# A change to a kernel

A Trainium2 kernel in Tile. Each change is traced through the code before it is run; then its result is given, and at the end why.

## The inputs

From the reference program:

~~~python
D_MODEL = 1024
BATCH = 1
SEQ = 512
DEPTH = 2
ATTN_HEADS_PER_GROUP = 8
ATTN_HEAD_DIM = 128
ATTN_WINDOWS = (128, 512, 2048)
ATTN_DILATIONS = (1, 4, 16)
N_ATTN_GROUPS = 3
ATTN_BLOCK = 128
ROPE_THETA = 500000.0
ROPE_DIM = ATTN_HEAD_DIM // 4
ATTN_QKV_WIDTH = N_ATTN_GROUPS * 3 * ATTN_HEADS_PER_GROUP * ATTN_HEAD_DIM
ATTN_OUT_WIDTH = ATTN_HEADS_PER_GROUP * ATTN_HEAD_DIM
SSM_EXPAND = 2
SSM_D_INNER = SSM_EXPAND * D_MODEL
SSM_HEAD_DIM = 64
SSM_HEADS = SSM_D_INNER // SSM_HEAD_DIM
SSM_STATE = 128
SSM_GROUPS = 8
SSM_CONV = 4
SSM_CHUNK = 128
SSM_CONV_DIM = SSM_D_INNER + 2 * SSM_GROUPS * SSM_STATE
SSM_IN_WIDTH = SSM_D_INNER + SSM_CONV_DIM + SSM_HEADS
D_FF = 2816
FFN_CONV = 3
NORM_EPS = 1e-5
kernel_name = "hybrid_dilated_attn_mamba2_convffn"
_drawn_inputs = setup_inputs
def setup_inputs(seed: int = 0) -> dict:
    key = jax.random.key(seed)
    ks = jax.random.split(key, 20)
    n_attn = (DEPTH + 1) // 2
    n_ssm = DEPTH // 2
    f32 = jnp.float32
    def nrm(k, shape, scale):
        return jax.random.normal(k, shape, dtype=f32) * scale
    u = jax.random.uniform(ks[7], (n_ssm, SSM_HEADS), dtype=f32)
    dt0 = jnp.exp(u * (math.log(0.1) - math.log(0.001)) + math.log(0.001))
    dt0 = jnp.maximum(dt0, 1e-4)
    dt_bias = dt0 + jnp.log(-jnp.expm1(-dt0))
    a_log = jnp.log(jax.random.uniform(ks[8], (n_ssm, SSM_HEADS), dtype=f32, minval=1.0, maxval=16.0))
    return {
        "x": nrm(ks[0], (BATCH, SEQ, D_MODEL), 1.0),
        "mix_norm_w": 1.0 + nrm(ks[1], (DEPTH, D_MODEL), 0.02),
        "attn_w_qkv": nrm(ks[2], (n_attn, D_MODEL, ATTN_QKV_WIDTH), D_MODEL ** -0.5),
        "attn_w_o": nrm(ks[3], (n_attn, ATTN_OUT_WIDTH, D_MODEL), ATTN_OUT_WIDTH ** -0.5),
        "ssm_w_in": nrm(ks[4], (n_ssm, D_MODEL, SSM_IN_WIDTH), D_MODEL ** -0.5),
        "ssm_conv_w": nrm(ks[5], (n_ssm, SSM_CONV, SSM_CONV_DIM), SSM_CONV ** -0.5),
        "ssm_conv_b": nrm(ks[6], (n_ssm, SSM_CONV_DIM), 0.01),
        "ssm_dt_bias": dt_bias,
        "ssm_a_log": a_log,
        "ssm_d": 1.0 + nrm(ks[9], (n_ssm, SSM_HEADS), 0.1),
        "ssm_norm_w": 1.0 + nrm(ks[10], (n_ssm, SSM_D_INNER), 0.02),
        "ssm_w_out": nrm(ks[11], (n_ssm, SSM_D_INNER, D_MODEL), SSM_D_INNER ** -0.5),
        "ffn_norm_w": 1.0 + nrm(ks[12], (DEPTH, D_MODEL), 0.02),
        "ffn_w_up": nrm(ks[13], (DEPTH, D_MODEL, 2 * D_FF), D_MODEL ** -0.5),
        "ffn_conv_w": nrm(ks[14], (DEPTH, FFN_CONV, 2 * D_FF), FFN_CONV ** -0.5),
        "ffn_conv_b": nrm(ks[15], (DEPTH, 2 * D_FF), 0.01),
        "ffn_w_down": nrm(ks[16], (DEPTH, D_FF, D_MODEL), D_FF ** -0.5),
        "final_norm_w": 1.0 + nrm(ks[17], (D_MODEL,), 0.02),
    }
def setup_inputs(seed=0):
    import zlib
    import numpy as np
    out = dict(_drawn_inputs(seed))
    spreads = {}
    factors = {'ssm_conv_b': 5.482, 'ssm_norm_w': 4.131, 'ffn_conv_b': 5.106, 'final_norm_w': 2.876}
    for name, (base, spread) in spreads.items():
        noise = np.random.default_rng([zlib.crc32(name.encode()), seed]).standard_normal(out[name].shape)
        drawn = base * np.exp(spread * noise) if base else spread * noise
        out[name] = __import__('jax').numpy.asarray(drawn.astype(out[name].dtype))
    for name, factor in factors.items():
        out[name] = (out[name] * factor).astype(out[name].dtype)
    return out
~~~

## The kernel

This version passes the check below.

~~~python
import math
from contextlib import ExitStack
import numpy as np
import concourse.bass as bass
import concourse.tile as tile
from concourse import mybir
from concourse._compat import with_exitstack
F32 = mybir.dt.float32
F32R = mybir.dt.float32r
AF = mybir.ActivationFunctionType
ALU = mybir.AluOpType
P = 128
S = 512
D = 1024
KD = D // P
DFF = 2816
NFF = DFF // P
NH = 8
NG = 3
DIL = 4
HD = 128
ROPE = 32
THETA = 500000.0
NSH = 32
NSG = 8
NCH = S // P
EPS = 1e-5
NEG = -1e30
FF_PARTS = ((0, 8), (8, 8), (16, 6))
C_MIX = 0
C_FFN = C_MIX + 2 * KD
C_FIN = C_FFN + 2 * KD
C_GN = C_FIN + KD
C_SCW = C_GN + 16
C_SCB = C_SCW + 32 * 4
C_FCW = C_SCB + 32
C_FCB = C_FCW + 2 * 44 * 3
C_DSK = C_FCB + 2 * 44
C_DTB = C_DSK + 16
C_ALG = C_DTB + NSH
C_END = C_ALG + NSH
SWAP = [(i + 16) % 32 for i in range(32)]
@with_exitstack
def trunk(ctx: ExitStack, tc: tile.TileContext, A, out):
    nc = tc.nc
    V, SC, G, T = nc.vector, nc.scalar, nc.gpsimd, nc.tensor
    dma = nc.sync.dma_start
    cp = ctx.enter_context(tc.tile_pool(name="cp", bufs=1))
    wr = ctx.enter_context(tc.tile_pool(name="wr", bufs=3))
    wh = ctx.enter_context(tc.tile_pool(name="wh", bufs=5))
    k2 = ctx.enter_context(tc.tile_pool(name="k2", bufs=2))
    sm = ctx.enter_context(tc.tile_pool(name="sm", bufs=4))
    ps = ctx.enter_context(tc.tile_pool(name="ps", bufs=3, space=bass.MemoryType.PSUM))
    att = tc.tile_pool(name="att", bufs=2)
    s3 = att.__enter__()
    def mm_bank(name):
        return ps.tile([P, 512], F32, tag="mm", name=name, bufs=3)
    def aux_bank(name):
        return ps.tile([P, 512], F32, tag="aux", name=name, bufs=3)
    def side_bank(name):
        return ps.tile([P, 512], F32, tag="side", name=name, bufs=2)
    def t2(name, tag, bufs, pool=k2, dtype=F32):
        return pool.tile([P, 512], dtype, tag=tag, name=name, bufs=bufs)
    def high_low(name):
        return t2(f"{name}h", "hl", 16, dtype=F32R), t2(f"{name}l", "hl", 16, dtype=F32R)
    par = cp.tile([P, C_END], F32, tag="par", name="par")
    ident = cp.tile([P, P], F32, tag="ident", name="ident")
    tri = cp.tile([P, P], F32, tag="tri", name="tri")
    ones = cp.tile([P, P], F32, tag="ones", name="ones")
    mhalf = cp.tile([P, 4], F32, tag="mhalf", name="mhalf")
    rcol = cp.tile([P, 4], F32, tag="rcol", name="rcol")
    xh = [cp.tile([P, S], F32R, tag=f"xh{k}", name=f"xh{k}") for k in range(KD)]
    xl = [cp.tile([P, S], F32R, tag=f"xl{k}", name=f"xl{k}") for k in range(KD)]
    rbc = cp.tile([P, S], F32, tag="rbc", name="rbc")
    cp.tile([P, 48], F32, tag="gap", name="gap")
    k2.tile([P, 16], F32, tag="gap2", name="gap2", bufs=1)
    dma(par[:, :C_FFN], A["par"][:, :C_FFN])
    V.memset(ones, 1.0)
    V.memset(mhalf, -0.5)
    SC.copy(rcol, mhalf)
    def col(c):
        return par[:, c : c + 1]
    def load_unit(src, name, n=1024, pieces=1, low=V, at=0):
        raw = wr.tile([P, 1024], F32, tag="raw", name=f"raw_{name}")
        hi, lo = (wh.tile([P, 1088], F32R, tag=t, name=f"{t}_{name}")[:, at : at + 1024] for t in ("hi", "lo"))
        for i in range(pieces):
            s = slice(i * n // pieces, (i + 1) * n // pieces)
            dma(raw[:, s], src[:, s])
            if i < pieces - 1:
                V.tensor_copy(hi[:, s], raw[:, s])
            else:
                SC.copy(hi[:, s], raw[:, s])
            low.tensor_tensor(lo[:, s], raw[:, s], hi.bitcast(F32)[:, s], op=ALU.subtract)
        return hi, lo
    def in_turns(ap):
        return ap.rearrange("p (a b f) -> p b a f", b=4, f=4)
    def long_product(dst, w, x, first, last):
        T.matmul(in_turns(dst), w, in_turns(x), start=first, stop=last)
    def mm3(dst, hi, lo, at, rh, rl, first, last):
        w_h = hi[:, at * P : (at + 1) * P]
        w_l = lo[:, at * P : (at + 1) * P]
        long_product(dst, w_h, rh, first, False)
        long_product(dst, w_h, rl, False, False)
        long_product(dst, w_l, rh, False, last)
    early = {}
    def project(src, name, low=V):
        if name in early:
            return early.pop(name)
        hi, lo = load_unit(src, name, low=low)
        t = mm_bank(name)
        for k in range(KD):
            mm3(t, hi, lo, k, xh[k], xl[k], k == 0, k == KD - 1)
        return t
    def norm_and_project(ssum, srcs):
        units = [(load_unit(src, name), mm_bank(name), name) for src, name in srcs]
        def part(i, ks):
            (hi, lo), t, _ = units[i]
            for k in ks:
                mm3(t, hi, lo, k, xh[k], xl[k], k == 0, k == KD - 1)
        with tc.manual_schedule(engines={mybir.EngineType.PE}):
            part(0, range(KD - 1))
            part(1, range(KD - 1))
            part(0, [KD - 1])
            part(1, [KD - 1])
            inv_rms(ssum, D, rcol)
            part(2, range(5))
            p = along_free(rcol, "rb")
            SC.copy(rbc, p)
            part(2, range(5, KD))
        for _, t, name in units:
            early[name] = t
    def prep(k, src, c_w, ssum):
        split(k, src, c_w)
        square(k, src, ssum)
    def split(k, src, c_w):
        SC.activation(xh[k], src, AF.Copy, scale=col(c_w + k))
        V.scalar_tensor_tensor(
            xl[k], src, col(c_w + k), xh[k].bitcast(F32), op0=ALU.mult, op1=ALU.subtract
        )
    def square(k, src, ssum, add=G):
        if k == 0:
            SC.activation(ssum, src, AF.Square)
        else:
            sq = t2("sq", "sq", 2)[:, : src.shape[-1]]
            SC.activation(sq, src, AF.Square)
            add.tensor_tensor(ssum, ssum, sq, op=ALU.add)
    def inv_rms(ssum, n, r, more=None):
        p = aux_bank("ss")
        cn = r.shape[-1]
        parts = [ssum] if more is None else [ssum, more]
        for i, part in enumerate(parts):
            for j in range(cn):
                T.matmul(
                    p[:, j : j + 1], part[:, j * P : (j + 1) * P], ones[:, 0:1], start=i == 0 and j == 0,
                    stop=i == len(parts) - 1 and j == cn - 1, skip_group_check=True,
                )
        ms = sm.tile([P, 4], F32, tag="ms", name="ms")
        V.tensor_scalar(ms[:, :cn], p[:, 0:cn], 1.0 / n, EPS, op0=ALU.mult, op1=ALU.add)
        G.tensor_tensor(r, ms[:, :cn], mhalf[:, :cn], op=ALU.pow)
    def along_free(r, name):
        p = aux_bank(name)
        for j in range(r.shape[-1]):
            T.matmul(
                p[:, j * P : (j + 1) * P], r[:, j : j + 1].to_broadcast([P, P]), ident,
                start=True, stop=True,
            )
        return p
    def down(n, load, ms, operand, kn, done, width=512, depth=1):
        held = []
        def finish():
            m, p, hi, lo, at = held.pop(0)
            mm3(p, hi, lo, at + kn - 1, *operand(kn - 1), kn == 1, True)
            done(m, p)
        for m in ms:
            hi, lo, at = load(m)
            p = mm_bank(f"{n}{m}")[:, :width]
            for c in range(kn - 1):
                mm3(p, hi, lo, at + c, *operand(c), c == 0, False)
            if len(held) == depth:
                finish()
            held.append((m, p, hi, lo, at))
        while held:
            finish()
    vt = {}
    def v_steps(g, half, pieces=1):
        state = {}
        n = f"v{g}{half}"
        def load(u):
            if u not in state:
                state[u] = load_unit(A["wv"][((g - 1) * 2 + half) * 4 + u], f"{n}{u}", pieces=pieces, at=32)
            return state[u]
        def step(u):
            if u == 0:
                state["p"] = [mm_bank(f"{n}{j}") for j in range(3)] + [aux_bank(f"{n}3")]
            hi, lo = load(u)
            for j in range(4):
                js = slice(j * P, (j + 1) * P)
                for b in range(2):
                    k = 2 * u + b
                    bs = slice(b * 512, (b + 1) * 512)
                    p = state["p"][j]
                    long_product(p, xh[k][:, js], hi[:, bs], k == 0, False)
                    long_product(p, xl[k][:, js], hi[:, bs], False, False)
                    long_product(p, xh[k][:, js], lo[:, bs], False, k == KD - 1)
            if u == 3:
                tiles = []
                for j in range(4):
                    v = t2(f"{n}_{j}", "v", 12, s3)
                    SC.activation(v, state["p"][j], AF.Copy, scale=rcol[:, j : j + 1])
                    tiles.append(v)
                vt[g, half] = tiles
        return load, [lambda u=u: step(u) for u in range(4)]
    ssum = t2("ssum", "ssum", 2)
    xps = []
    load, first = v_steps(1, 0, 2)
    warm = side_bank("warm")
    for _ in range(8):
        T.matmul(warm[:, 0:P], ones, ones, start=True, stop=True)
    with tc.manual_schedule(engines={mybir.EngineType.SP}):
        for k in range(KD):
            xp = t2(f"xp{k}", "v", 12, s3)
            dma(xp, A["xp"][k])
            split(k, xp, C_MIX)
            xps.append(xp)
            if k % 2 == 0:
                load(k // 2)
            elif k < 7:
                first[k // 2]()
        dma(ident, A["ident"])
        dma(par[:, C_FFN:], A["par"][:, C_FFN:])
    for k, xp in enumerate(xps):
        square(k, xp, ssum, V)
    inv_rms(ssum, D, rcol)
    first[3]()
    rb = along_free(rcol, "rb")
    SC.copy(rbc, rb)
    cr = t2("cr", "cr", 1, s3)
    sr = t2("sr", "sr", 1, s3)
    dma(cr, A["ropec"])
    dma(sr[0:ROPE, :], A["ropes"])
    mask = s3.tile([P, 512], F32, tag="mask", name="mask", bufs=1)
    dma(mask, A["mask"])
    V.tensor_tensor(cr, cr, rbc, op=ALU.mult)
    V.tensor_tensor(sr[0:ROPE, :], sr[0:ROPE, :], rbc[0:ROPE, :], op=ALU.mult)
    dma(tri, A["tri"])
    for f in v_steps(2, 0)[1]:
        f()
    qk, v0 = {}, {}
    def in_blocks(ap):
        return ap.rearrange("p (n r l) -> p r n l", n=4, r=DIL)
    def by_residue(ap):
        return ap.rearrange("p (r n l) -> p r n l", n=4, r=DIL)
    def qk_step(h, g, c):
        n = f"qk{h}{g}{c}"
        p = project(A["wqk"][h * 7 + 2 * g + c], n)
        t = t2(n, "qk", 10, s3)
        at, of = (in_blocks, by_residue) if g == 0 else ((lambda ap: ap),) * 2
        V.tensor_tensor(at(t), of(p), of(cr), op=ALU.mult)
        rot = t2("rot" + n, "rot", 2, s3)
        R = slice(0, ROPE)
        V.stream_shuffle(rot[R, :], p[R, :], SWAP)
        G.tensor_tensor(rot[R, :], rot[R, :], sr[R, :], op=ALU.mult)
        G.tensor_tensor(at(t)[R], at(t)[R], of(rot)[R], op=ALU.add)
        qk[h, g, c] = t
    def v0_step(h):
        n = f"v0{h}"
        p = project(A["wqk"][h * 7 + 6], n)
        t = t2("t" + n, "vt", 1, s3)
        V.tensor_tensor(in_blocks(t), by_residue(p), by_residue(rbc), op=ALU.mult)
        pv = aux_bank("pv")
        for j in range(4):
            T.transpose(pv[:, j * P : (j + 1) * P], t[:, j * P : (j + 1) * P], ident)
        v0[h] = t2(n, "v0", 2, s3)
        SC.copy(v0[h], pv)
    def qk_steps(h):
        steps = [lambda g=g, c=c: qk_step(h, g, c) for g in range(NG) for c in range(2)]
        return steps + [lambda: v0_step(h)]
    scale = HD ** -0.5
    oh, ol = [], []
    def attend(h):
        q, kk = ([qk[h, g, c] for g in range(NG)] for c in range(2))
        half = h // 4
        es = slice(h % 4 * P, (h % 4 + 1) * P)
        prs, pts = {}, {}
        own = sm.tile([P, 3, 2, 4], F32, tag="own", name="own", bufs=2)
        oth = sm.tile([P, 2, 2, 4], F32, tag="oth", name="oth", bufs=2)
        neg = sm.tile([P, 2, 4], F32, tag="neg", name="neg", bufs=2)
        def scores(i0):
            for i in (i0, i0 + 1):
                sc = side_bank("sc")
                ii = slice(i * P, (i + 1) * P)
                k0 = P if i == 0 else 0
                T.matmul(sc[:, k0:256], q[0][:, ii], kk[0][:, i * P - P + k0 : (i + 1) * P], start=True, stop=True)
                T.matmul(sc[:, 256:384], q[1][:, ii], kk[1][:, ii], start=True, stop=True)
                T.matmul(sc[:, 384:512], q[2][:, ii], kk[2][:, ii], start=True, stop=True)
                pr = t2("pr", "pr", 7, s3)
                prs[i] = pr
                for w, cs in enumerate((slice(k0, 256), slice(256, 512))):
                    V.tensor_tensor_reduce(
                        out=pr[:, cs], in0=sc[:, cs], in1=mask[:, cs], scale=1.0, scalar=NEG * 2,
                        op0=ALU.add, op1=ALU.max, accum_out=own[:, w, 0, i : i + 1],
                    )
                V.tensor_scalar(neg[:, :, i], own[:, 0:2, 0, i], -scale, None, op0=ALU.mult)
                for w, cs in enumerate((slice(k0, 256), slice(256, 512))):
                    SC.activation(
                        pr[:, cs], pr[:, cs], AF.Exp, bias=neg[:, w, i : i + 1], scale=scale,
                        accum_out=own[:, w, 1, i : i + 1],
                    )
        def join():
            V.tensor_copy(own[:, 2], own[:, 0])
            for a in range(4):
                for b in range(4):
                    V.tensor_copy(oth[32 * b : 32 * b + 32, :, :, a], own[32 * a : 32 * a + 32, 1:3, :, b])
            w = sm.tile([P, 5, 2, 4], F32, tag="join", name="join", bufs=2)
            top, ex, f = w[:, 0], w[:, 1:3], w[:, 3]
            V.tensor_tensor(top, own[:, 0:2, 0], oth[:, :, 0], op=ALU.max)
            V.tensor_tensor(ex[:, 0], own[:, 0:2, 0], top, op=ALU.subtract)
            V.tensor_tensor(ex[:, 1], oth[:, :, 0], top, op=ALU.subtract)
            SC.activation(ex, ex, AF.Exp, scale=scale)
            V.tensor_tensor(f, own[:, 0:2, 1], ex[:, 0], op=ALU.mult)
            V.tensor_tensor(top, oth[:, :, 1], ex[:, 1], op=ALU.mult)
            V.tensor_tensor(f, f, top, op=ALU.add)
            V.reciprocal(f, f)
            V.tensor_tensor(w[:, 4], ex[:, 0], f, op=ALU.mult)
            return w[:, 4]
        def by_key(i):
            k0 = P if i == 0 else 0
            pr = prs[i]
            for w, cs in enumerate((slice(k0, 256), slice(256, 512))):
                V.tensor_scalar(pr[:, cs], pr[:, cs], share[:, w, i : i + 1], None, op0=ALU.mult)
            pp = aux_bank("pp")
            for b in range(k0 // P, 4):
                T.transpose(pp[:, b * P : (b + 1) * P], pr[:, b * P : (b + 1) * P], ident)
            pt = t2("pt", "pt", 4, s3)
            SC.copy(pt[:, k0:], pp[:, k0:])
            pts[i] = pt
        def values(i):
            ii = slice(i * P, (i + 1) * P)
            for b in range(max(i - 1, 0), i + 1):
                T.matmul(
                    po[:, ii], v0[h][:, b * P : (b + 1) * P], pts[i][:, (b - i + 1) * P : (b - i + 2) * P],
                    start=b == max(i - 1, 0), stop=b == i,
                )
            for g in (1, 2):
                T.matmul(
                    pg[:, ii], vt[g, half][i][:, es],
                    pts[i][:, (g + 1) * P : (g + 2) * P], start=g == 1, stop=g == 2,
                )
        scores(0)
        yield
        scores(2)
        yield
        share = join()
        yield
        by_key(0)
        by_key(1)
        yield
        po, pg = aux_bank(f"po{h}"), aux_bank(f"pg{h}")
        values(0)
        by_key(2)
        values(1)
        by_key(3)
        yield
        values(2)
        values(3)
        o = t2(f"o{h}", "o", 1, s3)
        SC.copy(in_blocks(o), by_residue(pg))
        V.tensor_tensor(o, o, po, op=ALU.add)
        o_h, o_l = high_low(f"o{h}")
        SC.copy(o_h, o)
        V.tensor_tensor(o_l, o, o_h.bitcast(F32), op=ALU.subtract)
        oh.append(o_h)
        ol.append(o_l)
    def weave(core, stages, fill):
        cost = [getattr(f, "products", 24) for f in fill]
        done = 0
        for i in range(stages):
            next(core, None)
            while done < len(fill) and sum(cost[:done]) * stages < sum(cost) * (i + 1):
                fill[done]()
                done += 1
    wo_held = {}
    def wo_first(m):
        hi, lo = load_unit(A["wo"][m], f"wo{m}")
        p = mm_bank(f"wo{m}") if m < 3 or m > 4 else (aux_bank, side_bank)[m - 3](f"wo{m}")
        for h in range(NH - 1):
            mm3(p, hi, lo, h, oh[h], ol[h], h == 0, False)
        wo_held[m] = (hi, lo, p)
    for f in qk_steps(0):
        f()
    for h in range(NH):
        if h < NH - 1:
            fill = qk_steps(h + 1)
            if h == NH - 2:
                fill.pop()
        else:
            fill = qk_steps(h)[-1:] + [lambda m=m: wo_first(m) for m in range(4)]
        with ExitStack() as last:
            if h == NH - 1:
                last.enter_context(tc.manual_schedule(engines={mybir.EngineType.PE}))
            weave(attend(h), DIL + 2, fill)
            if h == NH - 1:
                wo_first(4)
        if h == 3:
            for f in v_steps(1, 1)[1] + v_steps(2, 1)[1]:
                f()
    att.__exit__(None, None, None)
    lp = ctx.enter_context(tc.tile_pool(name="lp", bufs=1, reuse_waits="tile"))
    xr = [lp.tile([P, S], F32, tag=f"xr{k}", name=f"xr{k}") for k in range(KD)]
    for k in range(KD):
        dma(xr[k], A["xt"][k])
    def natural(ap):
        return ap.rearrange("p (n l r) -> p n r l", n=4, r=DIL)
    ssum = t2("ssum1", "ssum", 2)
    for m in range(KD):
        if m not in wo_held:
            wo_first(m)
        hi, lo, p = wo_held[m]
        mm3(p, hi, lo, NH - 1, oh[-1], ol[-1], False, True)
        V.tensor_tensor(
            natural(xr[m]), natural(xr[m]), p.rearrange("p (n r l) -> p n r l", n=4, r=DIL),
            op=ALU.add
        )
        prep(m, xr[m], C_FFN, ssum)
    def conv(dst, src, c_w, c_b, taps):
        SC.activation(dst, src, AF.Identity, bias=col(c_b), scale=col(c_w + taps - 1))
        for j in range(1, taps):
            V.scalar_tensor_tensor(
                dst[:, j:], src[:, : S - j], col(c_w + taps - 1 - j), dst[:, j:],
                op0=ALU.mult, op1=ALU.add,
            )
    def ffn(layer, done):
        for part, (c0, cn) in enumerate(FF_PARTS):
            gh, gl = [], []
            for c in range(c0, c0 + cn):
                ab = []
                for gu in range(2):
                    i = 2 * c + gu
                    n = f"u{layer}_{i}"
                    p = project(A["wup"][layer * 44 + i], n)
                    us = t2("us" + n, "us", 3, lp)
                    V.tensor_tensor(us, p, rbc, op=ALU.mult)
                    a = t2("a" + n, "a", 13, lp)
                    conv(a, us, C_FCW + (layer * 44 + i) * 3, C_FCB + layer * 44 + i, 3)
                    ab.append(a)
                SC.activation(ab[0], ab[0], AF.Silu)
                G.tensor_tensor(ab[1], ab[0], ab[1], op=ALU.mult)
                g_h, g_l = high_low(f"g{c}")
                SC.copy(g_h, ab[1])
                G.tensor_tensor(g_l, ab[1], g_h.bitcast(F32), op=ALU.subtract)
                gh.append(g_h)
                gl.append(g_l)
            n = cn * P
            def load(m):
                i = (layer * len(FF_PARTS) + part) * KD + m
                return (*load_unit(A["wdn"][i][:, :n], f"wd{i}", n), 0)
            def add(m, p):
                V.tensor_tensor(xr[m], xr[m], p, op=ALU.add)
                if part == len(FF_PARTS) - 1:
                    done(m)
            if layer == 1 and part == len(FF_PARTS) - 1:
                finish(load, lambda c: (gh[c], gl[c]), cn)
                return
            down(f"wd{layer}{part}", load, range(KD), lambda c: (gh[c], gl[c]), cn, add)
    def up_first(layer):
        return [(A["wup"][layer * 44 + i], f"u{layer}_{i}") for i in range(3)]
    norm_and_project(ssum, up_first(0))
    ssum_a = t2("ssum2", "ssum", 2)
    ffn(0, lambda m: prep(m, xr[m], C_MIX + KD, ssum_a))
    norm_and_project(ssum_a, [(A["wdt"], "wdt"), (A["win"][0], "xs00"), (A["win"][2], "b0")])
    def b3(ap, n):
        return ap.unsqueeze(3).to_broadcast([ap.shape[0], ap.shape[1], ap.shape[2], n])
    c3 = lambda ap: ap.rearrange("p (c h) -> p c h", c=NCH)
    def cst(name):
        return lp.tile([P, P], F32, tag=name, name=name)
    dtt, adt, acs, dec, cdec = (cst(n) for n in ("dtt", "adt", "acs", "dec", "cdec"))
    rows = tc.dram_tile([NSH, S], F32, name="rows")
    dt3, dec3, cd3 = c3(dtt), c3(dec), c3(cdec)
    def decay_rates():
        p = project(A["wdt"], "wdt")
        draw = t2("draw", "us", 3, lp)
        V.tensor_tensor(draw[0:NSH, :], p[0:NSH, :], rbc[0:NSH, :], op=ALU.mult)
        pd = aux_bank("pd")
        for j in range(NCH):
            T.transpose(pd[:, j * NSH : (j + 1) * NSH], draw[0:NSH, j * P : (j + 1) * P], ident[0:NSH, 0:NSH])
        yield
        w = [t2("dtw", "tmp", 2, lp) for _ in range(2)]
        z, e, s1, sq1 = (w[0][:, i * P : (i + 1) * P] for i in range(4))
        po1, alg = (w[1][:, i * P : (i + 1) * P] for i in range(2))
        V.tensor_tensor(
            c3(z), c3(pd[:, 0:P]), par[:, C_DTB : C_DTB + NSH].unsqueeze(1).to_broadcast([P, NCH, NSH]),
            op=ALU.add,
        )
        V.scalar_tensor_tensor(e, z, -1.0, z, op0=ALU.mult, op1=ALU.max)
        SC.activation(e, e, AF.Exp, scale=-1.0)
        V.tensor_scalar(s1, e, 2.0, None, op0=ALU.add)
        V.reciprocal(s1, s1)
        V.tensor_tensor(s1, s1, e, op=ALU.mult)
        V.tensor_tensor(sq1, s1, s1, op=ALU.mult)
        V.tensor_scalar(po1, sq1, 1.0 / 17, None, op0=ALU.mult)
        for i in range(7, 0, -1):
            V.scalar_tensor_tensor(po1, po1, 1.0 / (2 * i + 1), sq1, op0=ALU.add, op1=ALU.mult)
        V.scalar_tensor_tensor(po1, po1, 1.0, s1, op0=ALU.add, op1=ALU.mult)
        V.tensor_scalar(z, z, 0.0, None, op0=ALU.max)
        V.scalar_tensor_tensor(dtt, po1, 2.0, z, op0=ALU.mult, op1=ALU.add)
        SC.activation(alg[:, 0:NSH], par[:, C_ALG : C_ALG + NSH], AF.Exp)
        V.scalar_tensor_tensor(
            c3(adt), c3(dtt), -1.0, alg[:, 0:NSH].unsqueeze(1).to_broadcast([P, NCH, NSH]),
            op0=ALU.mult, op1=ALU.mult,
        )
        yield
        pa = aux_bank("pa")
        T.matmul(pa[:, 0:P], tri, adt, start=True, stop=True)
        T.matmul(pa[:, P : 2 * P], ones, adt, start=True, stop=True)
        V.tensor_copy(acs, pa[:, 0:P])
        V.tensor_tensor(dec, pa[:, P : 2 * P], acs, op=ALU.subtract)
        SC.activation(dec, dec, AF.Exp)
        SC.activation(cdec, pa[:, P : 2 * P], AF.Exp)
        pr_ = aux_bank("prow")
        for c in range(NCH):
            T.matmul(pr_[0:NSH, c * P : (c + 1) * P], adt[:, c * NSH : (c + 1) * NSH], tri, start=True, stop=True)
        ar = t2("ar", "us", 3, lp)
        V.tensor_copy(ar[0:NSH, :], pr_[0:NSH, :])
        dma(rows, ar[0:NSH, :])
    def ssm_tile(i, c_conv, name):
        p = project(A["win"][i], name, V if c_conv is not None else G)
        us = t2("us" + name, *(("a", 13) if c_conv is None else ("us", 3)), lp)
        V.tensor_tensor(us, p, rbc, op=ALU.mult)
        if c_conv is None:
            SC.activation(us, us, AF.Silu)
            return us
        a = t2("a" + name, "a", 13, lp)
        conv(a, us, C_SCW + c_conv * 4, C_SCB + c_conv, 4)
        SC.activation(a, a, AF.Silu)
        return a
    def project_group(g, d):
        i = 6 * g
        return [
            lambda: d.update(x0=ssm_tile(i, 2 * g, f"xs{g}0")),
            lambda: d.update(b=ssm_tile(i + 2, 16 + g, f"b{g}")),
            lambda: d.update(c=ssm_tile(i + 3, 24 + g, f"c{g}")),
            lambda: d.update(x1=ssm_tile(i + 1, 2 * g + 1, f"xs{g}1")),
            lambda: d.update(z0=ssm_tile(i + 4, None, f"z{g}0")),
            lambda: d.update(z1=ssm_tile(i + 5, None, f"z{g}1")),
        ]
    two = lambda ap: ap.rearrange("p (h e) -> p h e", h=2)
    v4 = lambda ap, n=NCH: ap.rearrange("p (c h e) -> p c h e", c=n, h=2)
    def scan_group(g, d, ys):
        bt, ct, xs = d["b"], d["c"], (d["x0"], d["x1"])
        heads = [slice(4 * g + 2 * x, 4 * g + 2 * x + 2) for x in range(2)]
        xdt, xdd, prev, ee, lm = [], [], [], [], []
        def by_token(x):
            px = aux_bank("px")
            for c in range(NCH):
                T.transpose(px[:, c * P : (c + 1) * P], xs[x][:, c * P : (c + 1) * P], ident)
            t, u = t2("xdt", "xdt", 2, lp), t2("xdd", "tmp", 2, lp)
            V.tensor_tensor(v4(t), v4(px), b3(dt3[:, :, heads[x]], 64), op=ALU.mult)
            G.tensor_tensor(
                v4(u[:, 0:384], 3), v4(t[:, 0:384], 3), b3(dec3[:, 0:3, heads[x]], 64), op=ALU.mult
            )
            xdt.append(t)
            xdd.append(u)
        def states(x):
            pst = aux_bank("pst")
            for c in range(3):
                cs = slice(c * P, (c + 1) * P)
                T.matmul(pst[:, cs], btok[:, cs], xdd[x][:, cs], start=True, stop=True)
            t = t2("prev", "prev", 1, lp)
            SC.copy(t[:, 0:P], pst[:, 0:P])
            for c in range(1, 3):
                now, was = slice(c * P, (c + 1) * P), slice((c - 1) * P, c * P)
                V.tensor_tensor(
                    two(t[:, now]), two(t[:, was]),
                    cd3[:, c, heads[x]].unsqueeze(2).to_broadcast([P, 2, 64]), op=ALU.mult,
                )
                V.tensor_tensor(t[:, now], t[:, now], pst[:, now], op=ALU.add)
            prev.append(t)
        def decays(x):
            e_ = t2("ee", "ee", 2, lp)
            for hp in range(2):
                h = heads[x].start + hp
                t = t2("lm", "lm", 5, lp)
                dma(t, rows[h : h + 1, :].to_broadcast([P, S]))
                half = slice(hp * 64, (hp + 1) * 64)
                SC.activation(e_[half, P:512], t[half, P:512], AF.Exp)
                for c in range(NCH):
                    cs = slice(c * P, (c + 1) * P)
                    V.tensor_scalar(
                        t[:, cs], t[:, cs], acs[:, c * NSH + h : c * NSH + h + 1], 0.0,
                        op0=ALU.subtract, op1=ALU.min,
                    )
                SC.activation(t, t, AF.Exp)
                G.tensor_tensor(t, t, cb, op=ALU.mult)
                lm.append(t)
            ee.append(e_)
        def outputs(x):
            py, pf = side_bank("py"), side_bank("pf")
            with tc.manual_schedule(engines={mybir.EngineType.PE}):
                for c in range(NCH):
                    cs = slice(c * P, (c + 1) * P)
                    for hp in (1, 0):
                        T.matmul(
                            py[hp * 64 : (hp + 1) * 64, cs],
                            xdt[x][:, c * P + hp * 64 : c * P + (hp + 1) * 64], lm[2 * x + hp][:, cs],
                            start=True, stop=True,
                        )
                for c in reversed(range(1, NCH)):
                    T.matmul(
                        pf[:, c * P : (c + 1) * P], prev[x][:, (c - 1) * P : c * P],
                        ct[:, c * P : (c + 1) * P], start=True, stop=True,
                    )
            yt = t2("yt", "yt", 2, lp)
            V.tensor_tensor(ee[x][:, P:512], ee[x][:, P:512], pf[:, P:512], op=ALU.mult)
            V.scalar_tensor_tensor(
                yt, xs[x], col(C_DSK + 2 * g + x), py, op0=ALU.mult, op1=ALU.add
            )
            V.tensor_tensor(yt[:, P:512], yt[:, P:512], ee[x][:, P:512], op=ALU.add)
            V.tensor_tensor(yt, yt, d[f"z{x}"], op=ALU.mult)
            sq = t2("gsq", "sq", 2)
            SC.activation(sq, yt, AF.Square)
            return yt, sq
        by_token(0)
        pb = aux_bank("pb")
        for c in range(3):
            T.transpose(pb[:, c * P : (c + 1) * P], bt[:, c * P : (c + 1) * P], ident)
        btok = t2("btok", "btok", 1, lp)
        SC.copy(btok[:, 0:384], pb[:, 0:384])
        pc = aux_bank("pc")
        for c in range(NCH):
            cs = slice(c * P, (c + 1) * P)
            T.matmul(pc[:, cs], bt[:, cs], ct[:, cs], start=True, stop=True)
        cb = t2("cb", "cb", 2, lp)
        V.tensor_tensor(
            cb.rearrange("p (c i) -> p c i", c=NCH), pc.rearrange("p (c i) -> p c i", c=NCH),
            tri.unsqueeze(1).to_broadcast([P, NCH, P]), op=ALU.mult,
        )
        yield
        decays(0)
        states(0)
        by_token(1)
        yield
        y0, sq0 = outputs(0)
        decays(1)
        states(1)
        yield
        y1, sq1 = outputs(1)
        V.tensor_tensor(sq0, sq0, sq1, op=ALU.add)
        yield
        rg = sm.tile([P, 4], F32, tag="rg", name="rg")
        inv_rms(sq0, 2 * P, rg)
        yield
        prg = along_free(rg, "prg")
        for x, y in enumerate((y0, y1)):
            V.scalar_tensor_tensor(y, y, col(C_GN + 2 * g + x), prg, op0=ALU.mult, op1=ALU.mult)
            ys.append(high_low(f"y{g}{x}"))
            SC.copy(ys[-1][0], y)
        for y, (y_h, y_l) in zip((y0, y1), ys[-2:]):
            V.tensor_tensor(y_l, y, y_h.bitcast(F32), op=ALU.subtract)
    ssum_b = t2("ssum3", "ssum", 2)
    def write_groups(gs, ys):
        units = {}
        def load(i):
            if i not in units:
                units[i] = [load_unit(A["wso"][2 * g + i], f"wso{g}{i}") for g in gs]
        def step(m):
            i, at = divmod(m, 4)
            load(i)
            p = mm_bank(f"wso{gs[0]}{m}")
            n = 2 * len(gs)
            for c in range(n):
                hi, lo = units[i][c // 2]
                mm3(p, hi, lo, at * 2 + c % 2, *ys[2 * gs[0] + c], c == 0, c == n - 1)
            V.tensor_tensor(xr[m], xr[m], p, op=ALU.add)
        def timed(m):
            f = lambda: step(m)
            f.products = 6 * len(gs)
            return f
        return load, [timed(m) for m in range(KD)]
    ys = []
    tiles = [{} for _ in range(NSG)]
    ahead = [project_group(g, tiles[g]) for g in range(NSG)]
    w01, w23, w4, w56 = (write_groups(gs, ys)[1] for gs in ([0, 1], [2, 3], [4], [5, 6]))
    writes = [[], [], w01[:4], w01[4:], w23[:4], w23[4:], w4]
    def groups():
        weave(decay_rates(), 3, ahead[0])
        for g in range(NSG - 1):
            a, w = ahead[g + 1], writes[g]
            if g == NSG - 2:
                a = a[:4]
            n = -(-len(w) // len(a))
            fill = []
            for i, f in enumerate(a):
                fill += [f] + w[i * n : (i + 1) * n]
            weave(scan_group(g, tiles[g], ys), 6, fill)
    def last_group():
        scan = scan_group(NSG - 1, tiles[NSG - 1], ys)
        weave(scan, 3, ahead[NSG - 1][4:] + w56[:4])
        load7, w7 = write_groups([7], ys)
        next(scan)
        w56[4]()
        w56[5]()
        next(scan)
        w56[6]()
        load7(0)
        units = []
        def unit(i):
            name = f"u1_{i}"
            units.append((
                load_unit(A["wup"][44 + i], name), side_bank(name) if i in (1, 2) else mm_bank(name), name
            ))
        def part(i, *ks):
            (hi, lo), t, _ = units[i]
            for k in ks:
                mm3(t, hi, lo, k, xh[k], xl[k], k == 0, k == KD - 1)
        def row(m):
            w7[m]()
            SC.activation(xh[m], xr[m], AF.Copy, scale=col(C_FFN + KD + m))
            if m:
                low(m - 1)
            square(m, xr[m], ssum_b)
        def low(m):
            V.scalar_tensor_tensor(
                xl[m], xr[m], col(C_FFN + KD + m), xh[m].bitcast(F32), op0=ALU.mult, op1=ALU.subtract
            )
        with tc.manual_schedule(engines={mybir.EngineType.DVE, mybir.EngineType.Activation}):
            next(scan, None)
            w56[7]()
            row(0)
            unit(0)
            row(1)
            load7(1)
            row(2)
            row(3)
            unit(1)
            part(0, 0)
            row(4)
            part(0, 1)
            part(1, 0)
            row(5)
            unit(2)
            part(0, 2)
            part(1, 1)
            row(6)
            part(0, 3)
            part(1, 2)
            part(2, 0, 1)
            row(7)
            low(7)
            part(0, 4)
            part(1, 3)
            part(2, 2)
            unit(3)
            part(1, 4)
            part(2, 3, 4)
            for k in range(5, KD):
                for i in range(3):
                    part(i, k)
        inv_rms(ssum_b, D, rcol)
        part(3, *range(4))
        p = along_free(rcol, "rb")
        SC.copy(rbc, p)
        part(3, *range(4, KD))
        for _, t, name in units:
            early[name] = t
    with tc.manual_schedule(engines={mybir.EngineType.PE}):
        groups()
        last_group()
    def finish(load, operand, cn):
        for hf in range(2):
            ts = slice(hf * 256, (hf + 1) * 256)
            ssum = t2(f"ssum4{hf}", "ssum", 2)[:, 0:256]
            last = {}
            def add(m, p):
                x = xr[m][:, ts]
                V.tensor_tensor(x, x, p, op=ALU.add)
                if m < KD - 1:
                    square(m, x, ssum)
                else:
                    last["sq"] = t2("sq", "sq", 2)[:, 0:256]
                    SC.activation(last["sq"], x, AF.Square)
                w = t2(f"xw{m}", "a", 13, lp)[:, 0:256]
                SC.activation(w, x, AF.Copy, scale=col(C_FIN + m))
                last[m] = w
            down(f"wz{hf}", load, range(KD), lambda c: [t[:, ts] for t in operand(c)], cn, add, 256, 2 - hf)
            rc = sm.tile([P, 2], F32, tag="rc", name="rc", bufs=2)
            inv_rms(ssum, D, rc, last["sq"])
            p = along_free(rc, "rb")[:, 0:256]
            SC.copy(rbc[:, ts], p)
            for k in range(0, KD, 2):
                ot = t2("ot", "hl", 16)
                for i in range(2):
                    o = ot[:, i * 256 : (i + 1) * 256]
                    if k + i in (1, 4, 7):
                        G.tensor_tensor(o, last[k + i], rbc[:, ts], op=ALU.mult)
                    else:
                        V.tensor_tensor(o, last[k + i], p, op=ALU.mult)
                queue = nc.sync if k % 4 == 0 else nc.scalar
                queue.dma_start(out[k : k + 2, :, ts].rearrange("k p t -> p k t"), ot.rearrange("p (k t) -> p k t", k=2))
    ffn(1, None)
def _constants():
    f = np.float32
    t = (np.arange(S).reshape(P, DIL).T).reshape(-1)
    half = ROPE // 2
    inv = (f(THETA) ** (-np.arange(0, ROPE, 2, dtype=f) / f(ROPE))).astype(f)
    ang = (t.astype(f)[:, None] * inv[None, :]).astype(f)
    c, s = np.cos(ang).T.astype(f), np.sin(ang).T.astype(f)
    ropec = np.ones((P, S), f)
    ropec[:half], ropec[half:ROPE] = c, c
    ropes = np.concatenate([-s, s], 0).astype(f)
    l = np.arange(P)
    here = l % 32 * DIL + l // 32
    mask = np.full((P, 512), NEG, f)
    for b in range(2):
        d = here[:, None] - (here[None, :] + (b - 1) * P)
        mask[:, b * P : (b + 1) * P][(d >= 0) & (d <= 128)] = 0
    d = l[:, None] - l[None, :]
    mask[:, 256:384][d >= 0] = 0
    mask[:, 384:512][(d >= 0) & (d % 4 == 0)] = 0
    tri = (l[:, None] <= l[None, :]).astype(f)
    return {
        "ropec": ropec, "ropes": ropes, "mask": mask, "ident": np.eye(P, dtype=f),
        "tri": tri,
    }
def _cols(a):
    return np.asarray(a).reshape(-1, P).T
def _layout(i):
    a = {k: np.asarray(v) for k, v in i.items()}
    f = np.float32
    xt = a["x"].reshape(S, D).T
    xp = xt.reshape(D, P, DIL).transpose(0, 2, 1).reshape(KD, P, S)
    w = {"xt": xt.reshape(KD, P, S), "xp": xp}
    qkv = a["attn_w_qkv"][0].reshape(KD, P, NG, 3, NH, HD)
    qk = qkv[:, :, :, :2].transpose(4, 2, 3, 1, 0, 5).reshape(NH, 6, P, D)
    v0 = qkv[:, :, 0, 2].transpose(2, 1, 0, 3).reshape(NH, 1, P, D)
    w["wqk"] = np.concatenate([qk, v0], 1).reshape(56, P, D)
    w["wv"] = (
        qkv[:, :, 1:, 2].reshape(4, 2, P, 2, 2, 512).transpose(3, 4, 0, 2, 1, 5).reshape(16, P, D)
    )
    w["wo"] = a["attn_w_o"][0].reshape(NH, P, KD, P).transpose(2, 1, 0, 3).reshape(KD, P, D)
    w["wup"] = (
        a["ffn_w_up"].reshape(2, KD, P, 2, NFF, P).transpose(0, 4, 3, 2, 1, 5).reshape(88, P, D)
    )
    dn = a["ffn_w_down"].reshape(2, NFF, P, KD, P)
    wdn = np.zeros((2, len(FF_PARTS), KD, P, 8, P), f)
    for part, (c0, cn) in enumerate(FF_PARTS):
        wdn[:, part, :, :, :cn] = dn[:, c0 : c0 + cn].transpose(0, 3, 2, 1, 4)
    w["wdn"] = wdn.reshape(-1, P, 1024)
    win = a["ssm_w_in"][0]
    tiles = win[:, : 48 * P].reshape(KD, P, 48, P).transpose(2, 1, 0, 3).reshape(48, P, D)
    order = []
    for g in range(NSG):
        order += [16 + 2 * g, 17 + 2 * g, 32 + g, 40 + g, 2 * g, 2 * g + 1]
    w["win"] = tiles[order]
    wdt = np.zeros((KD, P, P), f)
    wdt[:, :, :NSH] = win[:, 48 * P :].reshape(KD, P, NSH)
    w["wdt"] = wdt.transpose(1, 0, 2).reshape(P, D)
    w["wso"] = (
        a["ssm_w_out"][0].reshape(NSG, 2, P, 2, 4, P).transpose(0, 3, 2, 4, 1, 5).reshape(16, P, D)
    )
    par = np.zeros((P, C_END), f)
    par[:, C_MIX:C_FFN] = _cols(a["mix_norm_w"])
    par[:, C_FFN:C_FIN] = _cols(a["ffn_norm_w"])
    par[:, C_FIN:C_GN] = _cols(a["final_norm_w"])
    par[:, C_GN:C_SCW] = _cols(a["ssm_norm_w"])
    par[:, C_SCW:C_SCB] = a["ssm_conv_w"][0].reshape(4, 32, P).transpose(2, 1, 0).reshape(P, -1)
    par[:, C_SCB:C_FCW] = _cols(a["ssm_conv_b"])
    fo = lambda t: t.reshape(t.shape[:-1] + (2, NFF, P))
    par[:, C_FCW:C_FCB] = fo(a["ffn_conv_w"]).transpose(4, 0, 3, 2, 1).reshape(P, -1)
    par[:, C_FCB:C_DSK] = fo(a["ffn_conv_b"]).transpose(3, 0, 2, 1).reshape(P, -1)
    par[:, C_DSK:C_DTB] = _cols(np.repeat(a["ssm_d"][0], 64))
    par[:, C_DTB:C_ALG] = a["ssm_dt_bias"]
    par[:, C_ALG:C_END] = a["ssm_a_log"]
    w["par"] = par
    return w
def kernel(**inputs):
    import concourse.bacc as bacc
    from concourse.bass_utils import run_bass_kernel_spmd
    arrays = {**_layout(inputs), **_constants()}
    nc = bacc.Bacc("TRN2", target_bir_lowering=False, num_devices=1, dynamic_dma_scratch_size=1024)
    feed, aps = {}, {}
    for name, a in arrays.items():
        a = np.ascontiguousarray(a)
        feed[f"in_{name}"] = a
        aps[name] = nc.dram_tensor(f"in_{name}", a.shape, mybir.dt.from_np(a.dtype), kind="ExternalInput").ap()
    out = nc.dram_tensor("out", (KD, P, S), F32, kind="ExternalOutput").ap()
    with tile.TileContext(nc, schedule_with_timeline_sim=True) as tc:
        trunk(tc, aps, out)
    r = run_bass_kernel_spmd(nc, [feed], core_ids=[0])
    return np.ascontiguousarray(np.asarray(r.results[0]["out"]).reshape(D, S).T).reshape(1, S, D)
~~~

## The check

Each version is built for the chip and then run in the instruction-level simulator with its race detector on. The run must end, and the outputs must be finite and agree with the reference within bounds. A version can fail by a data race, a semaphore race, a deadlock, NaN or inf, wrong values, a read of memory that it has not written, or a refusal by the build. The simulator fills memory that was never written with NaN and refuses most reads of bytes that still belong to an earlier tile. Tile gives a tile its slot at its first write; tiles of one tag take their slots in the order in which the code first writes them, while other ready work may be reordered; a deadlock over slots is found when the kernel is built.

## Change 1, to the kernel above

~~~diff
--- before.py
+++ after.py
@@ -144,8 +144,8 @@
             sq = t2("sq", "sq", 2)[:, : src.shape[-1]]
             SC.activation(sq, src, AF.Square)
             add.tensor_tensor(ssum, ssum, sq, op=ALU.add)
-    def inv_rms(ssum, n, r, more=None):
-        p = aux_bank("ss")
+    def inv_rms(ssum, n, r, more=None, bank=aux_bank):
+        p = bank("ss")
         cn = r.shape[-1]
         parts = [ssum] if more is None else [ssum, more]
         for i, part in enumerate(parts):
@@ -157,8 +157,8 @@
         ms = sm.tile([P, 4], F32, tag="ms", name="ms")
         V.tensor_scalar(ms[:, :cn], p[:, 0:cn], 1.0 / n, EPS, op0=ALU.mult, op1=ALU.add)
         G.tensor_tensor(r, ms[:, :cn], mhalf[:, :cn], op=ALU.pow)
-    def along_free(r, name):
-        p = aux_bank(name)
+    def along_free(r, name, bank=aux_bank):
+        p = bank(name)
         for j in range(r.shape[-1]):
             T.matmul(
                 p[:, j * P : (j + 1) * P], r[:, j : j + 1].to_broadcast([P, P]), ident,
@@ -371,12 +371,12 @@
         V.tensor_tensor(o_l, o, o_h.bitcast(F32), op=ALU.subtract)
         oh.append(o_h)
         ol.append(o_l)
-    def weave(core, stages, fill):
+    def weave(core, shares, fill):
         cost = [getattr(f, "products", 24) for f in fill]
         done = 0
-        for i in range(stages):
+        for i in range(len(shares)):
             next(core, None)
-            while done < len(fill) and sum(cost[:done]) * stages < sum(cost) * (i + 1):
+            while done < len(fill) and sum(cost[:done]) * sum(shares) < sum(cost) * sum(shares[: i + 1]):
                 fill[done]()
                 done += 1
     wo_held = {}
@@ -394,13 +394,16 @@
             if h == NH - 2:
                 fill.pop()
         else:
-            fill = qk_steps(h)[-1:] + [lambda m=m: wo_first(m) for m in range(4)]
-        with ExitStack() as last:
+            fill = qk_steps(h)[-1:] + [lambda m=m: wo_first(m) for m in range(3)]
+        core = attend(h)
+        weave(core, [1] * (DIL + 1), fill if h == NH - 1 else fill[:-1])
+        with tc.manual_schedule(engines={mybir.EngineType.PE}):
+            next(core, None)
             if h == NH - 1:
-                last.enter_context(tc.manual_schedule(engines={mybir.EngineType.PE}))
-            weave(attend(h), DIL + 2, fill)
-            if h == NH - 1:
+                wo_first(3)
                 wo_first(4)
+        if h < NH - 1:
+            fill[-1]()
         if h == 3:
             for f in v_steps(1, 1)[1] + v_steps(2, 1)[1]:
                 f()
@@ -647,9 +650,9 @@
         V.tensor_tensor(sq0, sq0, sq1, op=ALU.add)
         yield
         rg = sm.tile([P, 4], F32, tag="rg", name="rg")
-        inv_rms(sq0, 2 * P, rg)
-        yield
-        prg = along_free(rg, "prg")
+        inv_rms(sq0, 2 * P, rg, bank=side_bank)
+        yield
+        prg = along_free(rg, "prg", side_bank)
         for x, y in enumerate((y0, y1)):
             V.scalar_tensor_tensor(y, y, col(C_GN + 2 * g + x), prg, op0=ALU.mult, op1=ALU.mult)
             ys.append(high_low(f"y{g}{x}"))
@@ -671,6 +674,8 @@
                 hi, lo = units[i][c // 2]
                 mm3(p, hi, lo, at * 2 + c % 2, *ys[2 * gs[0] + c], c == 0, c == n - 1)
             V.tensor_tensor(xr[m], xr[m], p, op=ALU.add)
+            if gs[-1] == NSG - 1:
+                prep(m, xr[m], C_FFN + KD, ssum_b)
         def timed(m):
             f = lambda: step(m)
             f.products = 6 * len(gs)
@@ -680,27 +685,46 @@
     tiles = [{} for _ in range(NSG)]
     ahead = [project_group(g, tiles[g]) for g in range(NSG)]
     w01, w23, w4, w56 = (write_groups(gs, ys)[1] for gs in ([0, 1], [2, 3], [4], [5, 6]))
-    writes = [[], [], w01[:4], w01[4:], w23[:4], w23[4:], w4]
+    writes = [[], [], w01[:4], w01[4:], w23[:4], w23[4:], w4[:4]]
+    scans = []
+    def behind(g):
+        scans.append(scan_group(g, tiles[g], ys))
+        for i in range(4):
+            next(scans[g])
+            if g and i < 2:
+                next(scans[g - 1], None)
+            yield
     def groups():
-        weave(decay_rates(), 3, ahead[0])
+        decays = decay_rates()
+        next(decays)
+        for i, f in enumerate(ahead[0] + ahead[1][:1]):
+            f()
+            if i == 1:
+                next(decays)
+        next(decays, None)
         for g in range(NSG - 1):
             a, w = ahead[g + 1], writes[g]
-            if g == NSG - 2:
-                a = a[:4]
-            n = -(-len(w) // len(a))
-            fill = []
-            for i, f in enumerate(a):
-                fill += [f] + w[i * n : (i + 1) * n]
-            weave(scan_group(g, tiles[g], ys), 6, fill)
+            if g == 0:
+                fill = a[1:]
+            elif g == NSG - 2:
+                fill = [a[0], a[1], w[0], w[1], a[2], w[2], w[3], a[3]]
+            else:
+                fill = a[:3]
+                n = -(-len(w) // 3)
+                for i, f in enumerate(a[3:]):
+                    fill = fill + w[i * n : (i + 1) * n] + [f]
+            weave(behind(g), (17, 24, 21, 38), fill)
     def last_group():
-        scan = scan_group(NSG - 1, tiles[NSG - 1], ys)
-        weave(scan, 3, ahead[NSG - 1][4:] + w56[:4])
+        z0, z1 = ahead[NSG - 1][4:]
+        core = behind(NSG - 1)
+        for fill in ([z0, w4[4]], [z1, w4[5]], [w4[6], w4[7], w56[0]], w56[1:5]):
+            next(core)
+            for f in fill:
+                f()
+        scan = scans[-1]
         load7, w7 = write_groups([7], ys)
         next(scan)
-        w56[4]()
         w56[5]()
-        next(scan)
-        w56[6]()
         load7(0)
         units = []
         def unit(i):
@@ -709,52 +733,35 @@
                 load_unit(A["wup"][44 + i], name), side_bank(name) if i in (1, 2) else mm_bank(name), name
             ))
         def part(i, *ks):
+            if i == len(units):
+                unit(i)
             (hi, lo), t, _ = units[i]
             for k in ks:
                 mm3(t, hi, lo, k, xh[k], xl[k], k == 0, k == KD - 1)
-        def row(m):
-            w7[m]()
-            SC.activation(xh[m], xr[m], AF.Copy, scale=col(C_FFN + KD + m))
-            if m:
-                low(m - 1)
-            square(m, xr[m], ssum_b)
-        def low(m):
-            V.scalar_tensor_tensor(
-                xl[m], xr[m], col(C_FFN + KD + m), xh[m].bitcast(F32), op0=ALU.mult, op1=ALU.subtract
-            )
         with tc.manual_schedule(engines={mybir.EngineType.DVE, mybir.EngineType.Activation}):
             next(scan, None)
+            w56[6]()
             w56[7]()
-            row(0)
             unit(0)
-            row(1)
             load7(1)
-            row(2)
-            row(3)
-            unit(1)
-            part(0, 0)
-            row(4)
-            part(0, 1)
-            part(1, 0)
-            row(5)
-            unit(2)
-            part(0, 2)
-            part(1, 1)
-            row(6)
-            part(0, 3)
-            part(1, 2)
-            part(2, 0, 1)
-            row(7)
-            low(7)
-            part(0, 4)
-            part(1, 3)
-            part(2, 2)
-            unit(3)
-            part(1, 4)
-            part(2, 3, 4)
-            for k in range(5, KD):
-                for i in range(3):
-                    part(i, k)
+        for m in range(5):
+            w7[m]()
+        part(0, 0)
+        w7[5]()
+        part(0, 1)
+        part(1, 0)
+        w7[6]()
+        part(0, 2)
+        part(1, 1)
+        part(2, 0)
+        w7[7]()
+        for k in range(3, KD + 2):
+            for i in range(3):
+                if k - i < 5:
+                    part(i, k - i)
+        for k in range(5, KD):
+            for i in range(3):
+                part(i, k)
         inv_rms(ssum_b, D, rcol)
         part(3, *range(4))
         p = along_free(rcol, "rb")
~~~

### Trace

1. The diff in order.
 - `inv_rms` and `along_free` gain `bank=aux_bank`.
 - `weave` takes a list of shares.
 - The attention loop does five nexts in `weave`, and the sixth in a short PE-manual block. For h<7 `fill[-1]()` follows it. `wo_first(3)` moves next to `wo_first(4)`.
 - `scan_group` takes its `ss` and `prg` banks from tag `side` (2 bufs).
 - `write_groups` step calls `prep` for group 7.
 - `behind(g)` overlaps the tail of scan g-1 with scan g. `groups` and `last_group` are rewritten, and `row`, `low` and most of the manual DVE/ACT block go.

2. Do all `weave` callers pass sequences? They are `[1] * (DIL + 1)` and `(17, 24, 21, 38)`; the integer calls are removed. On the last share the condition is sum(cost[:done])·T < sum(cost)·T, true until every fill has run, so no fill is lost.

3. Attention yields. `attend` yields after scores(0), scores(2), join, by_key(0)/(1), and values(1)/by_key(3): five, then the tail. Five nexts plus `next(core, None)` reach the end, so `oh.append(o_h)` runs for every head.

4. Attention slots. For h<6 `fill[:-1]` is six qk steps, for h=6 five (v0_step popped).
 - Five fills of cost 24: at i=0 the test 0<120 gives one fill, and 120<120 stops it. Six fills: 0<144 and 120<144 give two.
 - Tag `qk` (10) holds at most 6+2 tiles before scores(2), the last reader of head h's six.
 - The held-back step runs before `attend(h+1)`, and v0_step(h+1) writes `v0[h+1]` before its use. For h=6 the popped v0_step(7) is the first fill at h=7, i=0, while values(0) comes at the fifth next. No missing key.

5. h=7, costs 4×24, five shares: i=0 v0, i=1 wo0, i=2 wo1, i=3 wo2. These hold three `mm` banks after v0's is released.
 - `aux`: po7 and pg7 held, pp in the third. By wo_first(3) the pp banks have been drained by `SC.copy(pt[:, k0:], pp[:, k0:])`, so one slot is free.
 - wo4 takes a side bank after the `sc` banks.
 - `hi`/`lo` (5): wo0 to wo4 hold exactly five, and nothing else loads before `mm3(p, hi, lo, NH - 1, ...)` releases the first. wo_first reads only oh[0..6], all present.
 - Could losing PE-manual over the first five stages create a cycle? Slots within a tag are still taken in code order, and in that order no tile needs a slot whose last reader comes later.

6. Does `v_steps(1, 1)` at h=3 overwrite half 0's `v` tiles early? It is traced after the tail of attend(3), the last reader. It closes there.

7. Decay rates. First `next` projects wdt from `early`. Fills 0 and 1 use early xs00 and b0; at i==1 stage two computes dtt and adt; then c0, x1, z0, z1 and xs10; the last next runs pa, prow and the `rows` DMA.
 - Banks: the three early `mm` tiles are drained before c0 needs one. `a` holds 7 of 13. `us` (3) takes draw, then projections, then ar; each predecessor has its reader earlier in code.
 - dtt, acs, dec, cdec and rows are all written before scan 0. For g=0, `a[1:]` excludes the xs10 already done.

8. Overlap of scans. `behind(g)`: i=0 scan g to its first yield, then inv_rms of g-1; i=1 scan g's decays(0)/states(0)/by_token(1), then the tail of g-1; i=2 outputs(0); i=3 outputs(1). Scan g-1 gets 4+2 nexts, exactly its five yields and the end.
 - `yt` (2): y0,y1 of g-1 are last read at i=1; scan g first writes yt at i=2.
 - `sq` (2): sq0 is read by inv_rms at i=0; the next write is at i=2.
 - `lm` (5), `ee`, `xdt`, `tmp`, `btok`, `prev`: all readers of g-1 ended at its i=3. Within a group, prev(0) is read by outputs(0) before states(1) writes its only slot.
 - `a` (13): groups g and g+1 make 12; the tail of g-1 reads no `a` tile.

9. Can the two side slots lock? The sequence is py, pf of g-1, ss, prg, then py, pf of g. ss waits for V's reads of g-1's outputs; prg likewise; py(g) waits for `V.tensor_scalar(ms...)`; pf waits for the two `V.scalar_tensor_tensor(y, y, ..., prg...)`. All precede on PE's code order, and V is not manual there. ss reads only columns 0:4 it wrote, and prg writes all 512. Semaphores are Tile's.

10. Are `ys` there for the writes? Loop g=2: costs 6×24+4×12=192. i=0: a0,a1 (4800 is not <3264). i=1, limit 7872: a2, then w0 (7200<7872). behind(2)'s i=1 already ended scan 1, so ys[0..3] exist. Loop 4 has the same numbers for w23. Loops 3 and 5 need nothing newer. Loop 6 uses w4 (group 4 finished in loop 5).

11. `hl` (16 = four groups). Group 4's pairs, written in loop 5, reuse group 0's: w01 finished in loop 3. Group 5 in loop 6 reuses group 1. Group 6 in last_group's second next reuses group 2: w23 finished in loop 5. Group 7 reuses group 3, also finished. No cycle.

12. last_group. z0, z1 run after nexts one and two; outputs(0) reads `d["z0"]` at next three, z1 at four. w56[0] runs after next three, when group 6 is in ys. Steps w4[4..7] and w56[0], [1:5], 5, 6, 7 cover all eight each.
 - `hi`/`lo`: the second w56 pair, load7(0), unit 0 and load7(1) are five. Units 1 to 3 follow the release of the w56 pair and load7(0).
 - Within the DVE/ACT manual block nothing waits on a later instruction of the block.

13. Removed `row`/`low`: `prep` writes xh, xl and ssum_b with the same scale column and G add. w7 is called after the scan ends, so ys[14], ys[15] exist; xh's earlier readers come before in code, and Tile tracks the overwrite.

14. Parts. Before the loop: part 0 has k 0–2, part 1 0–1, part 2 0. k=3 adds 0:3, 1:2, 2:1; k=4 adds 0:4, 1:3, 2:2; k=5 adds 1:4, 2:3; k=6 adds 2:4; k=7..9 nothing. The final loop adds 5,6,7 to each. Every start and stop occurs once. Unit creation by `i == len(units)` yields 1, 2, 3 in order. mm: u0 and u3 held, w7 uses the rest; side: u1 and u2 after ss and prg.

15. Weighing: the riskiest new access is the side-bank use by a scan tail beside the next group's py/pf, closed by the code order `next(scans[g])`, `next(scans[g - 1], None)` with outputs only at i=2. The new short PE-manual blocks are the remaining doubt, but their order is the code's, which needs no later release. The forecast is a pass.

Verdict before the run: it passes the check (chance of passing: 88 in 100).

### Result

The version passed the check.

## Why change 1 passed

A near version read memory that it had not written, or went out of bounds:

~~~text
RuntimeError: Attempt to read data for sbuf tensor dec_6853 (id: 911) accessed memory that's potentially conflicting with
  - qk621_3299 (line 63, id: 438)
~~~

From that version to this one:

~~~diff
--- before.py
+++ after.py
@@ -698,14 +698,13 @@
         decays = decay_rates()
         next(decays)
-        for i, f in enumerate(ahead[0]):
+        for i, f in enumerate(ahead[0] + ahead[1][:1]):
             f()
             if i == 1:
                 next(decays)
+        next(decays, None)
         for g in range(NSG - 1):
             a, w = ahead[g + 1], writes[g]
             if g == 0:
-                sums = lambda: next(decays, None)
-                sums.products = 0
-                fill = [a[0], sums, *a[1:]]
+                fill = a[1:]
             elif g == NSG - 2:
                 fill = [a[0], a[1], w[0], w[1], a[2], w[2], w[3], a[3]]
~~~

The easiest place to break is the hand-run start of `decay_rates()`, whose third stage makes the first write to `dec`. The generator has two yields, so three nexts are needed: `next(decays)` before the fills, one at `i == 1`, and `next(decays, None)` before `for g in range(NSG - 1)`. That last line runs `V.tensor_tensor(dec, ...)` and its Exp ahead of any scan.

The first reader is `by_token(0)` in `scan_group`, which multiplies by `b3(dec3[:, 0:3, heads[x]], 64)` on the first next of `behind(0)`.

The near version put the third next into the fill as `sums`. `weave` calls `next(core, None)` before any fill of that share, so `by_token(0)` was traced with `dec` still unwritten. `sums.products = 0` did not help: after `a[0]`, 2400 < 2448 still lets `sums` run in share 0, but only after that read. `acs`, `cdec` and `rows` are first read by the scan in share 1, after `sums`, so `dec` alone was early. The message names `dec_6853` and, as the conflicting tile, `qk621_3299` from the closed attention pool.

The deciding rule comes from the code's trace order and the check: a tile has a slot only from its first write, and the simulator refuses most reads of bytes that still belong to an earlier tile. Original kernel: `weave(decay_rates(), 3, ahead[0])` finished all stages before `scan_group`.

The trace in hindsight. The forecast was right. Step 7 decided it: the last next of `decay_rates` runs before the loop, so "dtt, acs, dec, cdec and rows are all written before scan 0". The near version's message confirms that this ordering was the fragile point. Step 15 ranked the side banks as riskiest. The pass settles, in the simulator, the doubt about the short PE-manual blocks and the side-bank sharing; neither is shown on a chip (not run). No step rested on left-out lines.

To carry over. When a staged generator is advanced by hand or moved into an interleaving list, check that the stage making the first write of each tile runs before the first stage of the other generator that reads it; here `weave` advances the core before any fill.
